# A change to a kernel

A Trainium2 kernel in raw Bass. Each change is traced through the code before it is run; then its result is given, and at the end why.

## The inputs

From the reference program:

~~~python
D_MODEL = 1024
BATCH = 1
SEQ = 256
DEPTH = 2
DEC_BATCH = 1
DEC_SEQ = 256
PAST_LEN = 128
PLE_DIM = 256
N_MIXERS = 2
N_MLA_LAYERS = (DEPTH + 1) // 2
N_GDN_LAYERS = DEPTH // 2
MLA_HEADS = 8
MLA_NOPE_DIM = 128
MLA_ROPE_DIM = 64
MLA_V_DIM = 128
MLA_Q_LORA = 256
MLA_KV_LORA = 128
MLA_IN_DIM = MLA_Q_LORA + MLA_KV_LORA + MLA_ROPE_DIM
ROPE_THETA = 10000.0
Q_BLOCK = 128
GDN_HEADS = 8
GDN_DK = 128
GDN_DV = 128
GDN_CONV = 5
GDN_CHUNK = 64
GDN_QKV_DIM = 2 * GDN_HEADS * GDN_DK + GDN_HEADS * GDN_DV
GDN_IN_DIM = GDN_QKV_DIM + GDN_HEADS * GDN_DV + 4 * GDN_HEADS
N_EXPERTS = 16
D_EXPERT = 1024
EC_CAPACITY_FACTOR = 2
NORM_EPS = 1e-6
kernel_name = 'hybrid_mla_gdn_ec_encoder'
~~~

The reference program's inputs, by name, type and shape:

~~~text
x_prompt: float32 [1, 256, 1024]
x_sample: float32 [1, 256, 1024]
p_prompt: float32 [2, 1, 256, 256]
p_sample: float32 [2, 1, 256, 256]
norm_mix_g: float32 [2, 1024]
norm_ffn_g: float32 [2, 1024]
norm_ple_g: float32 [2, 1024]
final_norm_g: float32 [1024]
mla_w_in: float32 [1, 1024, 448]
mla_q_norm_g: float32 [1, 256]
mla_w_qb: float32 [1, 256, 1536]
mla_kv_norm_g: float32 [1, 128]
mla_w_kvb: float32 [1, 128, 2048]
mla_w_out: float32 [1, 1024, 1024]
gdn_w_in: float32 [1, 1024, 4128]
gdn_conv_w: float32 [1, 5, 3072]
gdn_A_log: float32 [1, 2, 8]
gdn_dt_bias: float32 [1, 2, 8]
gdn_norm_g: float32 [1, 128]
gdn_w_out: float32 [1, 1024, 1024]
moe_w_router: float32 [2, 1024, 16]
moe_w_gate: float32 [2, 16, 1024, 1024]
moe_w_up: float32 [2, 16, 1024, 1024]
moe_w_down: float32 [2, 16, 1024, 1024]
ple_w_proj: float32 [2, 256, 1024]
ple_w_gate: float32 [2, 1024, 1024]
~~~

## The kernel

This version passes the check below. Parts that the changes do not touch are left out, as marked.

~~~python
from contextlib import ExitStack
import numpy as np
import concourse.bass as bass
from concourse import mybir
P = 128
F32 = mybir.dt.float32
U32 = mybir.dt.uint32
ALU = mybir.AluOpType
ACT = mybir.ActivationFunctionType
AX_X = mybir.AxisListType.X
D = 1024
KD = D // P
NS = 2
SEQ = 256
T = NS * SEQ
NJ = T // P
NT = SEQ // P
EPS = 1e-6
HEADS = 8
NOPE, ROPE, DV = 128, 64, 128
QL, KVL = 256, 128
LAT = QL + KVL + ROPE
SCALE = (NOPE + ROPE) ** -0.5
PLE = 256
NE = 16
FE = 1024
CAP = 2 * SEQ // NE
NSLOT = 8
SLOTW = 4096
HALF = 512
GRP = 4
NQ = NE // GRP
NTOK = NS * CAP
NPIECE = 6 * NE
LAYERS = range(2)
NBANK = 8
ROW_MIX, ROW_FFN, ROW_PLE, ROW_QN, ROW_KVN = 0, 16, 32, 48, 50
ROW_GDN = 51
NROWS = 52
GH = 8
CONV = 5
GQKV = 3 * D
LEVELS = 7
TRI_LE, TRI_GE, TRI_GT, TRI_LT = range(4)
F_G, F_BETA, F_NBETA, F_EG, F_BEG, F_KG, F_X, F_Y = range(8)
class Stage:
    def __init__(self, sem, name, n, readers, before=None):
        self.name, self.n, self.readers = name, n, readers
        self.filled = before.filled if before else sem(name + "_in_psum")
        self.read = before.read if before else {r: sem(f"{name}_read_{r}") for r in dict.fromkeys(readers)}
        self.past = before.past + before.n if before else 0
        self.past_read = {r: before.freed(max(i for i in range(before.n) if before.reader(i) == r))[1] if before else 0
                          for r in self.read}
        self.at = {}
    def full(self, count):
        return self.filled, self.past + count
    def reader(self, i):
        return self.readers[i % len(self.readers)]
    def freed(self, i):
        r = self.reader(i)
        per = self.readers.count(r)
        before = [x for x in range(i % len(self.readers)) if self.readers[x] == r]
        return self.read[r], self.past_read[r] + (i // len(self.readers)) * per + len(before) + 1
    def wait_read(self, eng, upto):
        need = {}
        for i in range(max(0, upto + 1 - len(self.readers)), upto + 1):
            s, c = self.freed(i)
            need[self.reader(i)] = (s, c)
        for s, c in need.values():
            eng.wait_ge(s, c)
class Ring:
    def __init__(self):
        self.order = []
    def add(self, stage, i):
        stage.at[i] = len(self.order)
        self.order.append((stage, i))
    def bank(self, stage, i):
        return stage.at[i] % NBANK
    def claim(self, pe, stage, i):
        at = stage.at[i] - NBANK
        if at >= 0:
            before, n = self.order[at]
            s, c = before.freed(n)
            pe.wait_ge(s, c)
def trunk_kernel(nc, x_prompt, x_sample, p_prompt, p_sample, norm_mix_g, norm_ffn_g, norm_ple_g,
# ... lines 86 to 89 left out
    with ExitStack() as ctx:
        def sb(name, shape, dt=F32):
            return ctx.enter_context(nc.sbuf_tensor(name, shape, dt))
        def sem(name):
            return ctx.enter_context(nc.semaphore(name))
        ring = sb("ring", [P, NSLOT, SLOTW])
        misc = sb("misc", [P, 6144])
        h = sb("h", [P, NJ, D])
        xn = sb("xn", [P, NJ, D])
        xt = sb("xt", [P, KD, T])
        work = sb("work", [P, D])
        ident = sb("ident", [P, P])
# ... lines 102 to 120 left out
        psum = ctx.enter_context(nc.psum_tensor("banks", [P, NBANK, HALF], F32))
        def slot(n, k, w):
            return ring[:, n, 0:k * w].rearrange("p (k w) -> p k w", k=k)
        lat = misc[:, 0:NJ * LAT].rearrange("p (j w) -> p j w", j=NJ)
# ... lines 125 to 146 left out
        afft = work[0:32, 64:320]
        topv = sb("topv", [32, CAP])
        topi = sb("topi", [32, CAP], U32)
        topf = sb("topf", [32, CAP])
        gcol = sb("gcol", [P, NQ, NS])
        spread = misc[0:32, 4096:5120].rearrange("p (a c) -> p a c", c=CAP)
        pin = misc[:, 0:1024].rearrange("p (j w) -> p j w", j=NJ)
        ptt = misc[:, 1024:2048].rearrange("p (k t) -> p k t", k=2)
        gate = misc[:, 2048:3072].rearrange("p (b w) -> p b w", b=2)
        prod = misc[:, 3072:4096].rearrange("p (b w) -> p b w", b=2)
        qkv = ring[:, 0:3, :].rearrange("p a w -> p (a w)").rearrange("p (c t) -> p c t", c=24)
        knat, vnat, znat = (slot(a, NJ, D).rearrange("p j (h w) -> p j h w", h=GH) for a in (3, 4, 5))
        pad = misc[:, 0:1040].rearrange("p (b s w) -> p b s w", b=2, s=NS)
        cacc = misc[:, 1040:2064].rearrange("p (b s w) -> p b s w", b=2, s=NS)
# ... lines 161 to 164 left out
        def lanes(buf):
            return [buf(s).rearrange("p (h w) -> p h w", h=4) for s in range(NS)]
# ... lines 167 to 174 left out
        banks = Ring()
        AV = ["act", "dve"]
        def stage(name, n, readers, add=True, before=None):
            st = Stage(sem, name, n, readers, before)
            if add:
                for i in range(n):
                    banks.add(st, i)
            return st
# ... lines 183 to 204 left out
        def gidx(r, s):
            return 2 * r + s
# ... lines 207 to 222 left out
        class Layer:
            pass
        def piece(kind, n, kh):
            if kind == "down":
                return (6 * n + 8 if n < NE - 1 else NPIECE - 2) + kh
            first = 6 * n - 2 if n else 0
            return first + (2 if kind == "up" else 0) + kh
        PER_LAYER = {"gather_in_psum": 4 * NQ, "gather_read_act": 2 * NQ, "gather_read_dve": 2 * NQ,
                     "w_used": NPIECE, "silu_done": NE, "hid_done": NE, "hid_t_in_psum": NE, "hid_t_done": NE,
                     "y_read_act": NE, "y_read_dve": NE, "scat_in_psum": 8 * NQ, "scat_free": 8 * NQ}
        moe_sem = {n: sem(n) for n in PER_LAYER}
        lay = []
        for l in range(2):
            L = Layer()
            lay.append(L)
            L.no = l
            L.rot = 3 * l
            prev = lay[0] if l else None
            if l == 1:
                s_xt1 = stage("xt", KD, AV, before=prev.s_pxt)
                s_ba = stage("gdn_ba", 1, ["dve"])
                s_cum = stage("decay_sums", 1, ["act"], add=False)
                s_qkv = stage("gdn_qkv", 24, ["act"], add=False)
# ... lines 246 to 269 left out
            L.s_at = stage("aff_t", 1, ["dve"], before=L.s_lg)
            L.s_gt = stage("top_t", 1, ["dve"], before=L.s_at)
            L.s_ib = stage("idx_rows", 2, ["dve"], before=L.s_gt)
            L.s_st = stage("scatter_t", 4, AV, before=prev and prev.s_st)
            L.done = {n: l * c for n, c in PER_LAYER.items()}
            L.s_pxt = stage("ple_xt", KD, AV, before=L.s_xt)
            L.s_ppt = stage("p_t", 2, ["dve"], before=prev and prev.s_ppt)
            L.s_pg = stage("ple_gate", 8, ["act"], add=False, before=prev and prev.s_pg)
            L.s_pp = stage("ple_proj", 8, ["dve"], add=False, before=prev and prev.s_pp)
            for i in range(8):
                banks.add(L.s_pg, i)
                banks.add(L.s_pp, i)
        vec_in, tab_in, x_in, out_done = sem("vec_in"), sem("tab_in"), sem("x_in"), sem("out_done")
        consts = sem("consts")
        act_link, dve_link, pool_link = sem("act_link"), sem("dve_link"), sem("pool_link")
        sq_done, sqrt_done, xn_done = sem("sq_done"), sem("sqrt_done"), sem("xn_done")
        loaded = [sem(f"slot{n}_loaded") for n in range(NSLOT)]
        p_in, ple_added = sem("p_in"), sem("ple_added")
        soft_max_done, prob_done, prob_scaled = sem("row_max_done"), sem("prob_done"), sem("prob_scaled")
        lat_norm, rope_k, rope_q = sem("lat_norm"), sem("rope_k"), sem("rope_q")
        soft_e, soft_n = sem("router_exp"), sem("router_softmax")
        top_done, spread_done, onehot_done, gcol_done = sem("top_done"), sem("spread_done"), sem("onehot_done"), sem("gcol_done")
        gdn_in, alog_in = sem("w_ba_in"), sem("alog_in")
        conv_done, silu_q, sq16, rt_done, qk_done = (sem(x) for x in ("conv_done", "qkv_silu", "qk_squares", "qk_sqrt", "qk_scaled"))
# ... lines 294 to 301 left out
        use = {}
        count = [0] * NSLOT
        def take(key, n):
            count[n] += 1
            use[key] = (loaded[n], 16 * count[n])
        for n, key in enumerate(["w_lat", "w_qb", "w_kvb", "w_mo0", "w_mo1"]):
            take(key, n)
        for l in range(2):
            lay[l].base = list(count)
            for n in range(NSLOT):
                count[n] += NPIECE // NSLOT
            for n, key in enumerate([f"ple_g0{l}", f"ple_g1{l}", f"ple_p{l}"]):
                take(key, (lay[l].rot + n) % NSLOT)
            if l == 0:
                for u in range(8):
                    take(f"gdn_in{u}", 6 + u % 2)
                take("gdn_out0", 2)
        expert_w = {"gate": moe_w_gate, "up": moe_w_up, "down": moe_w_down}
        def wait_use(eng, key):
            s, c = use[key]
            eng.wait_ge(s, c)
# ... lines 323 to 325 left out
        def _(sp):
            for s, x in enumerate((x_prompt, x_sample)):
                sp.dma_start(h[:, NT * s:NT * s + NT, :],
                             x[0].rearrange("(j p) d -> p j d", p=P)).then_inc(x_in, 16)
            sp.wait_ge(vec_in, 16 * 7)
            sp.dma_start(w_lat, mla_w_in[0].rearrange("(k p) n -> p k n", p=P)).then_inc(loaded[0], 16)
            sp.dma_start(w_qb, mla_w_qb[0].rearrange("(k p) n -> p k n", p=P)).then_inc(loaded[1], 16)
            sp.dma_start(w_kvb, mla_w_kvb[0]).then_inc(loaded[2], 16)
            wo = mla_w_out[0].rearrange("(k p) n -> p k n", p=P)
            for f in range(2):
                sp.dma_start(w_mo[f], wo[:, :, f * HALF:(f + 1) * HALF]).then_inc(loaded[3 + f], 16)
            def load_piece(l, m):
                if m < 4:
                    kind, n = ("gate", "up")[m // 2], 0
                elif m >= NPIECE - 2:
                    kind, n = "down", NE - 1
                else:
                    n = (m - 4) // 6 + 1
                    kind = ("gate", "up", "down")[(m - 4) % 6 // 2]
                    n -= kind == "down"
                kh = m % 2
                slot_n = (m + lay[l].rot) % NSLOT
                src = expert_w[kind][l, n].rearrange("(a p k) n -> p a k n", a=2, k=4)
                sp.dma_start(slot(slot_n, 4, D), src[:, kh, :, :]).then_inc(loaded[slot_n], 16)
            for l in LAYERS:
                if l == 1:
                    sp.wait_ge(moe_sem["w_used"], NPIECE)
                    wi = gdn_w_in[0].rearrange("(k p) n -> p k n", p=P)
                    sp.dma_start(wba[:, :, :], wi[:, :, 4 * D:4 * D + 32]).then_inc(gdn_in, 16)
                    for u in range(8):
                        if u >= 2:
                            v = u - 2
                            sp.wait_ge(*(s_qkv.full(4 * v + 4) if v < 6 else s_z.full(4 * (v - 5))))
                        sp.dma_start(slot(6 + u % 2, KD, HALF), wi[:, :, u * HALF:(u + 1) * HALF]).then_inc(loaded[6 + u % 2], 16)
                    wo = gdn_w_out[0].rearrange("(k p) n -> p k n", p=P)
                    sp.wait_ge(*s_z.full(8))
                    sp.dma_start(gw_out[1], wo[:, :, HALF:D]).then_inc(gdn_out1_in, 16)
                    sp.wait_ge(*s_vt.full(GH))
                    sp.dma_start(gw_out[0], wo[:, :, 0:HALF]).then_inc(loaded[2], 16)
                L = lay[l]
                if l == 0:
                    frees = [s_lat.full(NJ), s_qr.full(NJ), s_sc.full(16), s_mo.full(8), s_mo.full(8),
                             s_sc.full(16), s_sc.full(16), s_ot.full(16)]
                else:
                    frees = [s_av.freed(15)] * NSLOT
                    frees[5] = (gated, NJ)
                    frees[2] = s_go.full(8)
                for m in range(NSLOT):
                    sp.wait_ge(*frees[(m + L.rot) % NSLOT])
                    load_piece(l, m)
                for m in range(NSLOT, NPIECE):
                    sp.wait_ge(moe_sem["w_used"], m - NSLOT + 1 + L.done["w_used"])
                    load_piece(l, m)
                wg = ple_w_gate[l].rearrange("(k p) n -> p k n", p=P)
                for f in range(2):
                    sp.wait_ge(moe_sem["w_used"], NPIECE - NSLOT + f + 1 + L.done["w_used"])
                    n = (L.rot + f) % NSLOT
                    sp.dma_start(slot(n, KD, HALF), wg[:, :, f * HALF:(f + 1) * HALF]).then_inc(loaded[n], 16)
                sp.wait_ge(moe_sem["w_used"], NPIECE - NSLOT + 3 + L.done["w_used"])
                n = (L.rot + 2) % NSLOT
                sp.dma_start(slot(n, 2, D), ple_w_proj[l].rearrange("(k p) n -> p k n", p=P)).then_inc(loaded[n], 16)
                sp.wait_ge(moe_sem["w_used"], piece("up", NE - GRP - 1, 1) + 1 + L.done["w_used"])
                for s, x in enumerate((p_prompt, p_sample)):
                    sp.dma_start(pin[:, NT * s:NT * s + NT, :],
                                 x[l, 0].rearrange("(j p) d -> p j d", p=P)).then_inc(p_in, 16)
                if l == 1:
                    sp.wait_ge(moe_sem["scat_in_psum"], 8 * NQ + L.done["scat_in_psum"])
                    sp.dma_start(fg, final_norm_g.partition_broadcast(P)).then_inc(fg_in, 16)
            sp.wait_ge(out_ready, 4)
            for s, y in enumerate((y_prompt, y_sample)):
                sp.dma_start(y[0].rearrange("(j p) d -> p j d", p=P),
                             xn[:, NT * s:NT * s + NT, :]).then_inc(out_done, 16)
            sp.wait_ge(out_done, 32)
        @block.gpsimd
        def _(pool):
            n = [0]
            def link(ins):
                n[0] += 1
                ins.then_inc(pool_link, 1)
                pool.wait_ge(pool_link, n[0])
# ... lines 406 to 438 left out
                    def per_head(row, s):
                        return fac[:, row, NT * s + n, 8 * d + 4 * f:8 * d + 4 * f + 4].unsqueeze(2).to_broadcast([P, 4, P])
# ... lines 441 to 459 left out
        def norm_act(act, name, src, tag):
            i = norm_no[name]
            if i == 0:
                act.wait_ge(x_in, 32)
                act.wait_ge(consts, 1)
            prev = norms[i - 1] if i else None
            for j in range(NJ):
                if prev in ("mix0", "mix1"):
                    act.wait_ge(*(s_mo if prev == "mix0" else s_go).freed(2 * j + 1))
                elif prev in ("ffn0", "ffn1"):
                    act.wait_ge(moe_sem["scat_free"], 8 * NQ * int(prev[3]) + 8 * (NQ - 1) + 2 * j + 2)
                elif prev:
                    act.wait_ge(ple_added, 2 * NJ * int(prev[3]) + 2 * j + 2)
                act.activation(xn[:, j, :] if name[:3] == "ple" else work[:, :], h[:, j, :], ACT.Square,
                               accum_out=ss[:, j:j + 1]).then_inc(sq_done, 1)
                act.wait_ge(sq_done, 4 * i + j + 1)
            act.activation(rs[:, 0:NJ], ss[:, 0:NJ], ACT.Sqrt, bias=eps[:, :], scale=1.0 / D).then_inc(sqrt_done, 1)
        def gain(i):
            return gains[:, i:i + 1]
        def ffn_gain(i):
            return ffn_gains[:, i // 4, i % 4:i % 4 + 1]
        def xt_out(eng, which, st, row, from_=None):
            for k in range(KD):
                if st.reader(k) != which:
                    continue
                eng.wait_ge(*st.full(k + 1))
                src, dst, g = psum[:, banks.bank(st, k), :], xt[:, k, :], (from_ or gain)(row + k)
                if which == "act":
                    ins = eng.activation(dst, src, ACT.Copy, scale=g)
                else:
                    ins = eng.tensor_scalar(dst, src, g, None, ALU.mult)
                ins.then_inc(st.freed(k)[0], 1)
        @block.scalar
        def _(act):
            n = [0]
            def link(ins):
                n[0] += 1
                ins.then_inc(act_link, 1)
                act.wait_ge(act_link, n[0])
            def copy_out(st, i, dst, cols=HALF):
                act.wait_ge(*st.full(i + 1))
                act.activation(dst, psum[:, banks.bank(st, i), 0:cols], ACT.Copy).then_inc(st.freed(i)[0], 1)
# ... lines 502 to 599 left out
                def out(name, i, dst, func=ACT.Copy):
                    st = core[name]
                    act.wait_ge(*st.full(i + 1))
                    act.activation(dst, psum[:, banks.bank(st, i), :].rearrange("p (h w) -> p h w", h=4), func).then_inc(st.freed(i)[0], 1)
                def start_inverse():
                    for s in range(NS):
                        for b in (b_u[s], b_t[s]):
                            act.activation(b, ident[:, :].unsqueeze(1).to_broadcast([P, 4, P]), ACT.Copy).then_inc(ut_init, 1)
# ... lines 608 to 631 left out
            for l in LAYERS:
                if l == 1:
                    gdn_act()
                L = lay[l]
# ... lines 636 to 649 left out
                def gather_out(q):
                    for kp in (0, 2):
                        act.wait_ge(moe_sem["gather_in_psum"], 4 * q + kp + 1 + L.done["gather_in_psum"])
                        for k in (2 * kp, 2 * kp + 1):
                            src = psum[:, 6, (k % 2) * 256:(k % 2 + 1) * 256].rearrange("p (s e c) -> p s e c", s=NS, e=GRP)
                            dst = xg[:, q % 2, k, :, :].rearrange("p e (s c) -> p s e c", s=NS)
                            ins = act.activation(dst, src, ACT.Copy, scale=ffn_gain(8 * l + k))
                        ins.then_inc(moe_sem["gather_read_act"], 1)
                gather_out(0)
                for ex in range(NE + 1):
                    if ex < NE:
                        act.wait_ge(moe_sem["w_used"], piece("gate", ex, 1) + 1 + L.done["w_used"])
                        if ex:
                            act.wait_ge(moe_sem["hid_done"], ex + L.done["hid_done"])
                        act.activation(sg, psum[:, 2 * (ex % 2), :], ACT.Silu).then_inc(moe_sem["silu_done"], 1)
                    if ex:
                        act.wait_ge(moe_sem["hid_t_in_psum"], ex + L.done["hid_t_in_psum"])
                        act.activation(hid_t[:, (ex - 1) % 2, :, :], psum[:, 4, :].rearrange("p (k c) -> p k c", k=4),
                                       ACT.Copy).then_inc(moe_sem["hid_t_done"], 1)
                        if ex % GRP == 2 and ex // GRP + 1 < NQ:
                            gather_out(ex // GRP + 1)
                        act.wait_ge(moe_sem["w_used"], piece("down", ex - 1, 1) + 1 + L.done["w_used"])
                        i = (ex - 1) % GRP
                        for s in range(NS):
                            ins = act.activation(ybuf[32 * i:32 * i + 32, s, 0:HALF], psum[32 * s:32 * s + 32, 5, :], ACT.Copy)
                        ins.then_inc(moe_sem["y_read_act"], 1)
                    elif ex % GRP == 2:
                        gather_out(ex // GRP + 1)
                norm_act(act, f"ple{l}", None, 0)
                xt_out(act, "act", L.s_pxt, ROW_PLE + 8 * l)
                for i in range(8):
                    act.wait_ge(*L.s_pg.full(i + 1))
                    if i >= 2:
                        act.wait_ge(*L.s_pp.freed(i - 2))
                    act.activation(gate[:, i % 2, :], psum[:, banks.bank(L.s_pg, i), :],
                                   ACT.Sigmoid).then_inc(L.s_pg.freed(i)[0], 1)
            norm_act(act, "last", None, 0)
        @block.tensor
        def _(pe):
            def turn_xn(st, name):
                for k in range(KD):
                    banks.claim(pe, st, k)
                    for j in range(NJ):
                        if k == 0:
                            pe.wait_ge(xn_done, NJ * norm_no[name] + j + 1)
                        mm = pe.transpose(psum[:, banks.bank(st, k), j * P:(j + 1) * P],
                                          xn[:, j, k * P:(k + 1) * P], ident[:, :])
                    mm.then_inc(st.filled, 1)
            def product(st, i, lhs, rhs, n, cols, last=True):
                banks.claim(pe, st, i)
                for k in range(n):
                    mm = pe.matmul(psum[:, banks.bank(st, i), 0:cols], lhs(k), rhs(k), start=(k == 0), stop=(k == n - 1))
                mm.then_inc(st.filled, 1)
            pe.wait_ge(consts, 1)
            pe.wait_ge(vec_in, 16 * 7)
            pe.transpose(psum[:, banks.bank(s_vec, 0), 0:NROWS], rows[0:NROWS, :], ident[0:NROWS, 0:NROWS]).then_inc(s_vec.filled, 1)
            pe.transpose(psum[:, banks.bank(s_vec, 1), 0:CONV * 24], conv_rows, ident[0:CONV * 24, 0:CONV * 24]).then_inc(s_vec.filled, 1)
            turn_xn(s_xt0, "mix0")
            s_xt0.wait_read(pe, KD - 1)
# ... lines 709 to 713 left out
            for g in range(4):
                banks.claim(pe, s_lt, g)
                for j in range(NJ):
                    src = lat[:, j, g * P:(g + 1) * P] if g < 3 else krd[:, j, :]
                    mm = pe.transpose(psum[:, banks.bank(s_lt, g), j * P:(j + 1) * P], src, ident[:, :])
                mm.then_inc(s_lt.filled, 1)
            s_lt.wait_read(pe, 3)
            wait_use(pe, "w_qb")
# ... lines 722 to 820 left out
                def four(name, i, lhs, rhs, turn=False):
                    st = core[name]
                    banks.claim(pe, st, i)
                    for g in range(4):
                        o = psum[:, banks.bank(st, i), g * P:(g + 1) * P]
                        mm = pe.transpose(o, lhs(g), ident[:, :]) if turn else pe.matmul(o, lhs(g), rhs(g), start=True, stop=True)
                    mm.then_inc(st.filled, 1)
# ... lines 828 to 893 left out
            for l in LAYERS:
                if l == 1:
                    gdn_pe()
                L = lay[l]
# ... lines 898 to 904 left out
                for t in range(NT):
                    mm = pe.transpose(psum[0:32, banks.bank(L.s_at, 0), t * P:(t + 1) * P],
                                      aff[:, t, :, :].rearrange("p s e -> p (s e)"), ident[:, :])
                mm.then_inc(L.s_at.filled, 1)
                pe.wait_ge(top_done, l + 1)
                banks.claim(pe, L.s_gt, 0)
                pe.transpose(psum[0:32, banks.bank(L.s_gt, 0), 0:32], topv[:, :], ident[0:32, 0:32]).then_inc(L.s_gt.filled, 1)
                pe.wait_ge(spread_done, l + 1)
                for s in range(NS):
                    product(L.s_ib, s, lambda k: ones[0:32, :], lambda k: spread[:, 16 * s:16 * s + 16, :], 1, HALF)
                pe.wait_ge(onehot_done, 4 * (l + 1))
                for q in range(NQ):
                    banks.claim(pe, L.s_st, q)
                    for j in range(NJ):
                        mm = pe.transpose(psum[:, banks.bank(L.s_st, q), j * P:(j + 1) * P],
                                          oh[:, j, q * P:(q + 1) * P], ident[:, :])
                    mm.then_inc(L.s_st.filled, 1)
                L.s_st.wait_read(pe, 3)
                pe.wait_ge(gcol_done, l + 1)
                def gather(q):
                    for kp in range(4):
                        if q and kp < 2:
                            if q >= 2:
                                pe.wait_ge(moe_sem["scat_free"], 8 * (q - 1) + L.done["scat_free"])
                            else:
                                who = ("act", "dve")[kp]
                                pe.wait_ge(moe_sem["gather_read_" + who], 2 + L.done["gather_read_" + who])
                        if kp >= 2:
                            who = ("act", "dve")[kp % 2]
                            pe.wait_ge(moe_sem["gather_read_" + who], 2 * q + 1 + L.done["gather_read_" + who])
                        for k in range(2):
                            for s in range(NS):
                                o = psum[:, 6 + kp % 2, k * 256 + s * P:k * 256 + (s + 1) * P]
                                c0 = (2 * kp + k) * P
                                for t in range(NT):
                                    mm = pe.matmul(o, xn[:, NT * s + t, c0:c0 + P], oh[:, NT * s + t, q * P:(q + 1) * P],
                                                   start=(t == 0), stop=(t == NT - 1))
                        mm.then_inc(moe_sem["gather_in_psum"], 1)
                def unit_product(kind, n, bank, tokens):
                    for kh in range(2):
                        m = piece(kind, n, kh)
                        r = (m + L.rot) % NSLOT
                        pe.wait_ge(loaded[r], 16 * (L.base[r] + m // NSLOT + 1))
                        w = slot(r, 4, D)
                        for k in range(4):
                            for f in range(2):
                                mm = pe.matmul(psum[64 * f:64 * f + 64, bank, :], tokens(4 * kh + k), w[:, k, f * HALF:(f + 1) * HALF],
                                               start=(kh == 0 and k == 0), stop=(kh == 1 and k == 3))
                        mm.then_inc(moe_sem["w_used"], 1)
                def turn_hidden(n):
                    pe.wait_ge(moe_sem["hid_done"], n + 1 + L.done["hid_done"])
                    if n:
                        pe.wait_ge(moe_sem["hid_t_done"], n + L.done["hid_t_done"])
                    for ft in range(4):
                        mm = pe.transpose(psum[:, 4, ft * P:(ft + 1) * P], hid[:, ft * P:(ft + 1) * P], ident[:, :])
                    mm.then_inc(moe_sem["hid_t_in_psum"], 1)
                def scatter(q):
                    pe.wait_ge(moe_sem["y_read_act"], GRP * (q + 1) + L.done["y_read_act"])
                    pe.wait_ge(moe_sem["y_read_dve"], GRP * (q + 1) + L.done["y_read_dve"])
                    for g in range(8):
                        j, f = g // 2, g % 2
                        if g >= 2:
                            pe.wait_ge(moe_sem["scat_free"], 8 * q + g - 1 + L.done["scat_free"])
                        elif q < NQ - 1:
                            who = ("act", "dve")[g]
                            pe.wait_ge(moe_sem["gather_read_" + who], 2 * (q + 2) + L.done["gather_read_" + who])
                        else:
                            pe.wait_ge(moe_sem["scat_free"], 8 * q + L.done["scat_free"])
                        pe.matmul(psum[:, 6 + g % 2, :], sc[:, q, j, :], ybuf[:, j // NT, f * HALF:(f + 1) * HALF],
                                  start=True, stop=True).then_inc(moe_sem["scat_in_psum"], 1)
                gather(0)
                for ex in range(NE + 1):
                    if ex < NE:
                        q, i = ex // GRP, ex % GRP
                        if i == 0:
                            for who in ("act", "dve"):
                                pe.wait_ge(moe_sem["gather_read_" + who], 2 * (q + 1) + L.done["gather_read_" + who])
                        if ex >= 2:
                            pe.wait_ge(moe_sem["hid_done"], ex - 1 + L.done["hid_done"])
# ... lines 984 to 986 left out
                    if ex < NE:
                        unit_product("up", ex, 2 * (ex % 2) + 1, lambda k: xg[:, q % 2, k, i, :])
                        if i == 1 and q:
                            scatter(q - 1)
                        if i == 2 and q + 1 < NQ:
                            gather(q + 1)
                    if ex:
                        pe.wait_ge(moe_sem["hid_t_done"], ex + L.done["hid_t_done"])
                        if ex >= 2:
                            pe.wait_ge(moe_sem["y_read_act"], ex - 1 + L.done["y_read_act"])
                            pe.wait_ge(moe_sem["y_read_dve"], ex - 1 + L.done["y_read_dve"])
                        unit_product("down", ex - 1, 5, lambda k: hid_t[:, (ex - 1) % 2, k % 4, 64 * (k // 4):64 * (k // 4) + 64])
                scatter(NQ - 1)
                turn_xn(L.s_pxt, f"ple{l}")
                pe.wait_ge(p_in, 32 * (l + 1))
                for k in range(2):
                    banks.claim(pe, L.s_ppt, k)
                    for j in range(NJ):
                        mm = pe.transpose(psum[:, banks.bank(L.s_ppt, k), j * P:(j + 1) * P], pin[:, j, k * P:(k + 1) * P], ident[:, :])
                    mm.then_inc(L.s_ppt.filled, 1)
                L.s_pxt.wait_read(pe, KD - 1)
                L.s_ppt.wait_read(pe, 1)
                for key in (f"ple_g0{l}", f"ple_g1{l}", f"ple_p{l}"):
                    wait_use(pe, key)
                wp = slot((L.rot + 2) % NSLOT, 2, D)
                for i in range(8):
                    j, f = i // 2, i % 2
                    product(L.s_pg, i, lambda k: xt[:, k, j * P:(j + 1) * P], lambda k: slot((L.rot + f) % NSLOT, KD, HALF)[:, k, :], KD, HALF)
                    product(L.s_pp, i, lambda k: ptt[:, k, j * P:(j + 1) * P], lambda k: wp[:, k, f * HALF:(f + 1) * HALF], 2, HALF)
        @block.vector
        def _(dve):
            n = [0]
            def link(ins):
                n[0] += 1
                ins.then_inc(dve_link, 1)
                dve.wait_ge(dve_link, n[0])
            def norm(name):
                i = norm_no[name]
                dve.wait_ge(sqrt_done, i + 1 + (2 if i else 0))
                link(dve.reciprocal(rs[:, 24:24 + NJ], rs[:, 0:NJ]))
                for j in range(NJ):
                    dst, src = xn[:, j, :], h[:, j, :]
                    if name[:3] == "ffn":
                        dst = dst.rearrange("p (a k q) -> p a k q", a=2, k=4)
                        src = src.rearrange("p (a q k) -> p a k q", a=2, k=4)
                    dve.tensor_scalar(dst, src, rs[:, 24 + j:25 + j], None, ALU.mult).then_inc(xn_done, 1)
            def copy_out(st, i, dst, cols=HALF):
                dve.wait_ge(*st.full(i + 1))
                dve.tensor_copy(dst, psum[:, banks.bank(st, i), 0:cols]).then_inc(st.freed(i)[0], 1)
# ... lines 1036 to 1199 left out
                def bank4(name, i):
                    dve.wait_ge(core[name].filled, i + 1)
                    return psum[:, banks.bank(core[name], i), :].rearrange("p (h w) -> p h w", h=4)
                def done(name, i, ins):
                    ins.then_inc(core[name].freed(i)[0], 1)
# ... lines 1205 to 1207 left out
                    def per_head(row, s):
                        return fac[:, row, NT * s + n, 8 * d + 4 * f:8 * d + 4 * f + 4].unsqueeze(2).to_broadcast([P, 4, P])
                    def block(v, turned):
                        side = (d + turned) % 2
                        return blocks[:, 2 * v + side, :].unsqueeze(1).to_broadcast([P, 4, P])
# ... lines 1213 to 1285 left out
            for l in LAYERS:
                if l == 1:
                    gdn_dve()
                L = lay[l]
# ... lines 1290 to 1335 left out
                def gather_out(q):
                    for kp in (1, 3):
                        dve.wait_ge(moe_sem["gather_in_psum"], 4 * q + kp + 1 + L.done["gather_in_psum"])
                        for k in (2 * kp, 2 * kp + 1):
                            src = psum[:, 7, (k % 2) * 256:(k % 2 + 1) * 256].rearrange("p (s e c) -> p s e c", s=NS, e=GRP)
                            dst = xg[:, q % 2, k, :, :].rearrange("p e (s c) -> p s e c", s=NS)
                            ins = dve.tensor_scalar(dst, src, ffn_gain(8 * l + k), None, ALU.mult)
                        ins.then_inc(moe_sem["gather_read_dve"], 1)
                def scatter_add(q):
                    for g in range(8):
                        j, f = g // 2, g % 2
                        dve.wait_ge(moe_sem["scat_in_psum"], 8 * q + g + 1 + L.done["scat_in_psum"])
                        hv = h[:, j, f * HALF:(f + 1) * HALF]
                        dve.tensor_tensor(hv, hv, psum[:, 6 + g % 2, :], ALU.add).then_inc(moe_sem["scat_free"], 1)
                gather_out(0)
                for ex in range(NE + 1):
                    if ex < NE:
                        dve.wait_ge(moe_sem["w_used"], piece("up", ex, 1) + 1 + L.done["w_used"])
                        dve.wait_ge(moe_sem["silu_done"], ex + 1 + L.done["silu_done"])
                        dve.tensor_tensor(hid.rearrange("p (k q) -> p q k", k=4), sg.rearrange("p (q k) -> p q k", k=4),
                                          psum[:, 2 * (ex % 2) + 1, :].rearrange("p (q k) -> p q k", k=4),
                                          ALU.mult).then_inc(moe_sem["hid_done"], 1)
                        if ex % GRP == 1 and ex > GRP:
                            scatter_add(ex // GRP - 1)
                        if ex % GRP == 2 and ex // GRP + 1 < NQ:
                            gather_out(ex // GRP + 1)
                    if ex:
                        dve.wait_ge(moe_sem["w_used"], piece("down", ex - 1, 1) + 1 + L.done["w_used"])
                        i = (ex - 1) % GRP
                        for s in range(NS):
                            ins = dve.tensor_copy(ybuf[32 * i:32 * i + 32, s, HALF:D], psum[64 + 32 * s:96 + 32 * s, 5, :])
                        ins.then_inc(moe_sem["y_read_dve"], 1)
                scatter_add(NQ - 1)
                dve.wait_ge(moe_sem["scat_free"], 8 * NQ + L.done["scat_free"])
                norm(f"ple{l}")
                xt_out(dve, "dve", L.s_pxt, ROW_PLE + 8 * l)
                for k in range(2):
                    copy_out(L.s_ppt, k, ptt[:, k, :])
                for i in range(8):
                    j, f = i // 2, i % 2
                    dve.wait_ge(*L.s_pg.freed(i))
                    dve.wait_ge(*L.s_pp.full(i + 1))
                    dve.tensor_tensor(prod[:, i % 2, :], gate[:, i % 2, :], psum[:, banks.bank(L.s_pp, i), :],
                                      ALU.mult).then_inc(L.s_pp.freed(i)[0], 1)
                    dve.wait_ge(*L.s_pp.freed(i))
                    hv = h[:, j, f * HALF:(f + 1) * HALF]
                    dve.tensor_tensor(hv, hv, prod[:, i % 2, :], ALU.add).then_inc(ple_added, 1)
            norm("last")
            dve.wait_ge(fg_in, 16)
            dve.wait_ge(xn_done, NJ * len(norms))
            for j in range(NJ):
                dve.tensor_tensor(xn[:, j, :], xn[:, j, :], fg, ALU.mult).then_inc(out_ready, 1)
_ORDER = ['x_prompt', 'x_sample', 'p_prompt', 'p_sample', 'norm_mix_g', 'norm_ffn_g', 'norm_ple_g',
# ... lines 1389 to 1391 left out
def kernel(**inputs):
# ... lines 1393 to 1399 left out
    for name in _ORDER + list(tables):
        a = tables[name] if name in tables else np.ascontiguousarray(inputs[name])
        arrays[f"in_{name}"] = a
        args.append(nc.dram_tensor(f"in_{name}", a.shape, mybir.dt.from_np(a.dtype), kind="ExternalInput").ap())
    for name in ("y_prompt", "y_sample"):
        args.append(nc.dram_tensor(f"out_{name}", (1, SEQ, D), F32, kind="ExternalOutput").ap())
# ... lines 1406 to 1409 left out
~~~

## The check

Each version is built for the chip and then run in the instruction-level simulator with its race detector on. The run must end, and the outputs must be finite and agree with the reference within bounds. A version can fail by a data race, a semaphore race, a deadlock, NaN or inf, wrong values, a read of memory that it has not written, or a refusal by the build. The simulator fills memory that was never written with NaN and refuses most reads of bytes that still belong to an earlier tile.

## Change 1, to the kernel above

~~~diff
--- before.py
+++ after.py
@@ -32,6 +32,8 @@
 NQ = NE // GRP
 NTOK = NS * CAP
 NPIECE = 6 * NE
+NARROW = 60
+PPE = 10
 LAYERS = range(2)
 NBANK = 8
 ROW_MIX, ROW_FFN, ROW_PLE, ROW_QN, ROW_KVN = 0, 16, 32, 48, 50
@@ -150,8 +152,14 @@
         topf = sb("topf", [32, CAP])
         gcol = sb("gcol", [P, NQ, NS])
         spread = misc[0:32, 4096:5120].rearrange("p (a c) -> p a c", c=CAP)
-        pin = misc[:, 0:1024].rearrange("p (j w) -> p j w", j=NJ)
-        ptt = misc[:, 1024:2048].rearrange("p (k t) -> p k t", k=2)
+        def w_proj(l):
+            return ring[:, ple_slot(l, 0), 0:2048].rearrange("p (k w) -> p k w", k=2)
+        def pin(l):
+            return ring[:, ple_slot(l, 0), 2048:3072].rearrange("p (j w) -> p j w", j=NJ)
+        def ptt(l):
+            return ring[:, ple_slot(l, 0), 3072:4096].rearrange("p (k t) -> p k t", k=2)
+        def pp(l):
+            return ring[:, ple_slot(l, 1), :].rearrange("p (j w) -> p j w", j=NJ)
         gate = misc[:, 2048:3072].rearrange("p (b w) -> p b w", b=2)
         prod = misc[:, 3072:4096].rearrange("p (b w) -> p b w", b=2)
         qkv = ring[:, 0:3, :].rearrange("p a w -> p (a w)").rearrange("p (c t) -> p c t", c=24)
@@ -227,7 +235,18 @@
                 return (6 * n + 8 if n < NE - 1 else NPIECE - 2) + kh
             first = 6 * n - 2 if n else 0
             return first + (2 if kind == "up" else 0) + kh
-        PER_LAYER = {"gather_in_psum": 4 * NQ, "gather_read_act": 2 * NQ, "gather_read_dve": 2 * NQ,
+        def slot_of(l, m):
+            if m < NARROW:
+                return (m + 3 * l) % NSLOT
+            return ((4, 5, 6, 7, 0, 1)[(m - NARROW) % 6] + 3 * l) % NSLOT
+        def user_before(m):
+            return max(x for x in range(m) if slot_of(0, x) == slot_of(0, m))
+        def nth_load(l, m):
+            return sum(slot_of(l, x) == slot_of(l, m) for x in range(m + 1))
+        def ple_slot(l, n):
+            return (2 + n + 3 * l) % NSLOT
+        PER_LAYER = {"p_t_in_psum": 2, "p_t_read": 2, "pp_in_psum": 8, "pp_read": 8,
+                     "gather_in_psum": 4 * NQ, "gather_read_act": 2 * NQ, "gather_read_dve": 2 * NQ,
                      "w_used": NPIECE, "silu_done": NE, "hid_done": NE, "hid_t_in_psum": NE, "hid_t_done": NE,
                      "y_read_act": NE, "y_read_dve": NE, "scat_in_psum": 8 * NQ, "scat_free": 8 * NQ}
         moe_sem = {n: sem(n) for n in PER_LAYER}
@@ -236,7 +255,6 @@
             L = Layer()
             lay.append(L)
             L.no = l
-            L.rot = 3 * l
             prev = lay[0] if l else None
             if l == 1:
                 s_xt1 = stage("xt", KD, AV, before=prev.s_pxt)
@@ -273,18 +291,13 @@
             L.s_st = stage("scatter_t", 4, AV, before=prev and prev.s_st)
             L.done = {n: l * c for n, c in PER_LAYER.items()}
             L.s_pxt = stage("ple_xt", KD, AV, before=L.s_xt)
-            L.s_ppt = stage("p_t", 2, ["dve"], before=prev and prev.s_ppt)
-            L.s_pg = stage("ple_gate", 8, ["act"], add=False, before=prev and prev.s_pg)
-            L.s_pp = stage("ple_proj", 8, ["dve"], add=False, before=prev and prev.s_pp)
-            for i in range(8):
-                banks.add(L.s_pg, i)
-                banks.add(L.s_pp, i)
+            L.s_pg = stage("ple_gate", 8, ["act"], before=prev and prev.s_pg)
         vec_in, tab_in, x_in, out_done = sem("vec_in"), sem("tab_in"), sem("x_in"), sem("out_done")
         consts = sem("consts")
         act_link, dve_link, pool_link = sem("act_link"), sem("dve_link"), sem("pool_link")
         sq_done, sqrt_done, xn_done = sem("sq_done"), sem("sqrt_done"), sem("xn_done")
         loaded = [sem(f"slot{n}_loaded") for n in range(NSLOT)]
-        p_in, ple_added = sem("p_in"), sem("ple_added")
+        ple_added, ple_mult = sem("ple_added"), sem("ple_mult")
         soft_max_done, prob_done, prob_scaled = sem("row_max_done"), sem("prob_done"), sem("prob_scaled")
         lat_norm, rope_k, rope_q = sem("lat_norm"), sem("rope_k"), sem("rope_q")
         soft_e, soft_n = sem("router_exp"), sem("router_softmax")
@@ -308,10 +321,12 @@
             take(key, n)
         for l in range(2):
             lay[l].base = list(count)
-            for n in range(NSLOT):
-                count[n] += NPIECE // NSLOT
-            for n, key in enumerate([f"ple_g0{l}", f"ple_g1{l}", f"ple_p{l}"]):
-                take(key, (lay[l].rot + n) % NSLOT)
+            for m in range(NPIECE):
+                count[slot_of(l, m)] += 1
+            for key, n in ((f"ple_p{l}", 0), (f"ple_g0{l}", 2), (f"ple_g1{l}", 3)):
+                take(key, ple_slot(l, n))
+            count[ple_slot(l, 0)] += 2
+            use[f"ple_p{l}"] = (loaded[ple_slot(l, 0)], 16 * count[ple_slot(l, 0)])
             if l == 0:
                 for u in range(8):
                     take(f"gdn_in{u}", 6 + u % 2)
@@ -344,7 +359,7 @@
                     kind = ("gate", "up", "down")[(m - 4) % 6 // 2]
                     n -= kind == "down"
                 kh = m % 2
-                slot_n = (m + lay[l].rot) % NSLOT
+                slot_n = slot_of(l, m)
                 src = expert_w[kind][l, n].rearrange("(a p k) n -> p a k n", a=2, k=4)
                 sp.dma_start(slot(slot_n, 4, D), src[:, kh, :, :]).then_inc(loaded[slot_n], 16)
             for l in LAYERS:
@@ -371,23 +386,23 @@
                     frees[5] = (gated, NJ)
                     frees[2] = s_go.full(8)
                 for m in range(NSLOT):
-                    sp.wait_ge(*frees[(m + L.rot) % NSLOT])
+                    sp.wait_ge(*frees[slot_of(l, m)])
                     load_piece(l, m)
                 for m in range(NSLOT, NPIECE):
-                    sp.wait_ge(moe_sem["w_used"], m - NSLOT + 1 + L.done["w_used"])
+                    if m == NARROW + 6:
+                        sp.wait_ge(moe_sem["w_used"], NARROW - 1 + L.done["w_used"])
+                        n = ple_slot(l, 0)
+                        sp.dma_start(w_proj(l), ple_w_proj[l].rearrange("(k p) n -> p k n", p=P)).then_inc(loaded[n], 16)
+                        for s, x in enumerate((p_prompt, p_sample)):
+                            sp.dma_start(pin(l)[:, NT * s:NT * s + NT, :],
+                                         x[l, 0].rearrange("(j p) d -> p j d", p=P)).then_inc(loaded[n], 16)
+                    sp.wait_ge(moe_sem["w_used"], user_before(m) + 1 + L.done["w_used"])
                     load_piece(l, m)
                 wg = ple_w_gate[l].rearrange("(k p) n -> p k n", p=P)
                 for f in range(2):
-                    sp.wait_ge(moe_sem["w_used"], NPIECE - NSLOT + f + 1 + L.done["w_used"])
-                    n = (L.rot + f) % NSLOT
+                    sp.wait_ge(moe_sem["w_used"], NPIECE - 6 + f + 1 + L.done["w_used"])
+                    n = ple_slot(l, 2 + f)
                     sp.dma_start(slot(n, KD, HALF), wg[:, :, f * HALF:(f + 1) * HALF]).then_inc(loaded[n], 16)
-                sp.wait_ge(moe_sem["w_used"], NPIECE - NSLOT + 3 + L.done["w_used"])
-                n = (L.rot + 2) % NSLOT
-                sp.dma_start(slot(n, 2, D), ple_w_proj[l].rearrange("(k p) n -> p k n", p=P)).then_inc(loaded[n], 16)
-                sp.wait_ge(moe_sem["w_used"], piece("up", NE - GRP - 1, 1) + 1 + L.done["w_used"])
-                for s, x in enumerate((p_prompt, p_sample)):
-                    sp.dma_start(pin[:, NT * s:NT * s + NT, :],
-                                 x[l, 0].rearrange("(j p) d -> p j d", p=P)).then_inc(p_in, 16)
                 if l == 1:
                     sp.wait_ge(moe_sem["scat_in_psum"], 8 * NQ + L.done["scat_in_psum"])
                     sp.dma_start(fg, final_norm_g.partition_broadcast(P)).then_inc(fg_in, 16)
@@ -655,6 +670,11 @@
                             dst = xg[:, q % 2, k, :, :].rearrange("p e (s c) -> p s e c", s=NS)
                             ins = act.activation(dst, src, ACT.Copy, scale=ffn_gain(8 * l + k))
                         ins.then_inc(moe_sem["gather_read_act"], 1)
+                def project_out(part):
+                    for i in range(4 * part, 4 * part + 4):
+                        act.wait_ge(moe_sem["pp_in_psum"], i + 1 + L.done["pp_in_psum"])
+                        act.activation(pp(l)[:, i // 2, (i % 2) * HALF:(i % 2 + 1) * HALF], psum[:, 6 + i % 2, :],
+                                       ACT.Copy).then_inc(moe_sem["pp_read"], 1)
                 gather_out(0)
                 for ex in range(NE + 1):
                     if ex < NE:
@@ -668,6 +688,9 @@
                                        ACT.Copy).then_inc(moe_sem["hid_t_done"], 1)
                         if ex % GRP == 2 and ex // GRP + 1 < NQ:
                             gather_out(ex // GRP + 1)
+                        if ex == PPE + 2:
+                            project_out(0)
+                            project_out(1)
                         act.wait_ge(moe_sem["w_used"], piece("down", ex - 1, 1) + 1 + L.done["w_used"])
                         i = (ex - 1) % GRP
                         for s in range(NS):
@@ -680,7 +703,7 @@
                 for i in range(8):
                     act.wait_ge(*L.s_pg.full(i + 1))
                     if i >= 2:
-                        act.wait_ge(*L.s_pp.freed(i - 2))
+                        act.wait_ge(ple_mult, 8 * l + i - 1)
                     act.activation(gate[:, i % 2, :], psum[:, banks.bank(L.s_pg, i), :],
                                    ACT.Sigmoid).then_inc(L.s_pg.freed(i)[0], 1)
             norm_act(act, "last", None, 0)
@@ -943,8 +966,8 @@
                 def unit_product(kind, n, bank, tokens):
                     for kh in range(2):
                         m = piece(kind, n, kh)
-                        r = (m + L.rot) % NSLOT
-                        pe.wait_ge(loaded[r], 16 * (L.base[r] + m // NSLOT + 1))
+                        r = slot_of(l, m)
+                        pe.wait_ge(loaded[r], 16 * (L.base[r] + nth_load(l, m)))
                         w = slot(r, 4, D)
                         for k in range(4):
                             for f in range(2):
@@ -965,6 +988,8 @@
                         j, f = g // 2, g % 2
                         if g >= 2:
                             pe.wait_ge(moe_sem["scat_free"], 8 * q + g - 1 + L.done["scat_free"])
+                        elif q == NQ - 2:
+                            pe.wait_ge(moe_sem["pp_read"], 7 + g + L.done["pp_read"])
                         elif q < NQ - 1:
                             who = ("act", "dve")[g]
                             pe.wait_ge(moe_sem["gather_read_" + who], 2 * (q + 2) + L.done["gather_read_" + who])
@@ -972,6 +997,29 @@
                             pe.wait_ge(moe_sem["scat_free"], 8 * q + L.done["scat_free"])
                         pe.matmul(psum[:, 6 + g % 2, :], sc[:, q, j, :], ybuf[:, j // NT, f * HALF:(f + 1) * HALF],
                                   start=True, stop=True).then_inc(moe_sem["scat_in_psum"], 1)
+                def ple_bank(i):
+                    if i >= 2:
+                        pe.wait_ge(moe_sem["pp_read"], i - 1 + L.done["pp_read"])
+                    else:
+                        pe.wait_ge(moe_sem["p_t_read"], i + 1 + L.done["p_t_read"])
+                    return 6 + i % 2
+                def turn_p():
+                    wait_use(pe, f"ple_p{l}")
+                    for k in range(2):
+                        who = ("act", "dve")[k]
+                        pe.wait_ge(moe_sem["gather_read_" + who], 2 * NQ + L.done["gather_read_" + who])
+                        for j in range(NJ):
+                            mm = pe.transpose(psum[:, 6 + k, j * P:(j + 1) * P], pin(l)[:, j, k * P:(k + 1) * P], ident[:, :])
+                        mm.then_inc(moe_sem["p_t_in_psum"], 1)
+                def project_p(part):
+                    pe.wait_ge(moe_sem["p_t_read"], 2 + L.done["p_t_read"])
+                    for i in range(4 * part, 4 * part + 4):
+                        j, f = i // 2, i % 2
+                        b = ple_bank(i)
+                        for k in range(2):
+                            mm = pe.matmul(psum[:, b, :], ptt(l)[:, k, j * P:(j + 1) * P], w_proj(l)[:, k, f * HALF:(f + 1) * HALF],
+                                           start=(k == 0), stop=(k == 1))
+                        mm.then_inc(moe_sem["pp_in_psum"], 1)
                 gather(0)
                 for ex in range(NE + 1):
                     if ex < NE:
@@ -990,29 +1038,26 @@
                             scatter(q - 1)
                         if i == 2 and q + 1 < NQ:
                             gather(q + 1)
+                        if ex == PPE + 1:
+                            turn_p()
+                        if ex == PPE + 2:
+                            project_p(1)
                     if ex:
                         pe.wait_ge(moe_sem["hid_t_done"], ex + L.done["hid_t_done"])
                         if ex >= 2:
                             pe.wait_ge(moe_sem["y_read_act"], ex - 1 + L.done["y_read_act"])
                             pe.wait_ge(moe_sem["y_read_dve"], ex - 1 + L.done["y_read_dve"])
                         unit_product("down", ex - 1, 5, lambda k: hid_t[:, (ex - 1) % 2, k % 4, 64 * (k // 4):64 * (k // 4) + 64])
+                        if ex == PPE + 1:
+                            project_p(0)
                 scatter(NQ - 1)
                 turn_xn(L.s_pxt, f"ple{l}")
-                pe.wait_ge(p_in, 32 * (l + 1))
-                for k in range(2):
-                    banks.claim(pe, L.s_ppt, k)
-                    for j in range(NJ):
-                        mm = pe.transpose(psum[:, banks.bank(L.s_ppt, k), j * P:(j + 1) * P], pin[:, j, k * P:(k + 1) * P], ident[:, :])
-                    mm.then_inc(L.s_ppt.filled, 1)
                 L.s_pxt.wait_read(pe, KD - 1)
-                L.s_ppt.wait_read(pe, 1)
-                for key in (f"ple_g0{l}", f"ple_g1{l}", f"ple_p{l}"):
+                for key in (f"ple_g0{l}", f"ple_g1{l}"):
                     wait_use(pe, key)
-                wp = slot((L.rot + 2) % NSLOT, 2, D)
                 for i in range(8):
                     j, f = i // 2, i % 2
-                    product(L.s_pg, i, lambda k: xt[:, k, j * P:(j + 1) * P], lambda k: slot((L.rot + f) % NSLOT, KD, HALF)[:, k, :], KD, HALF)
-                    product(L.s_pp, i, lambda k: ptt[:, k, j * P:(j + 1) * P], lambda k: wp[:, k, f * HALF:(f + 1) * HALF], 2, HALF)
+                    product(L.s_pg, i, lambda k: xt[:, k, j * P:(j + 1) * P], lambda k: slot(ple_slot(l, 2 + f), KD, HALF)[:, k, :], KD, HALF)
         @block.vector
         def _(dve):
             n = [0]
@@ -1359,6 +1404,10 @@
                             scatter_add(ex // GRP - 1)
                         if ex % GRP == 2 and ex // GRP + 1 < NQ:
                             gather_out(ex // GRP + 1)
+                        if ex == PPE + 1:
+                            for k in range(2):
+                                dve.wait_ge(moe_sem["p_t_in_psum"], k + 1 + L.done["p_t_in_psum"])
+                                dve.tensor_copy(ptt(l)[:, k, :], psum[:, 6 + k, :]).then_inc(moe_sem["p_t_read"], 1)
                     if ex:
                         dve.wait_ge(moe_sem["w_used"], piece("down", ex - 1, 1) + 1 + L.done["w_used"])
                         i = (ex - 1) % GRP
@@ -1369,15 +1418,13 @@
                 dve.wait_ge(moe_sem["scat_free"], 8 * NQ + L.done["scat_free"])
                 norm(f"ple{l}")
                 xt_out(dve, "dve", L.s_pxt, ROW_PLE + 8 * l)
-                for k in range(2):
-                    copy_out(L.s_ppt, k, ptt[:, k, :])
                 for i in range(8):
                     j, f = i // 2, i % 2
                     dve.wait_ge(*L.s_pg.freed(i))
-                    dve.wait_ge(*L.s_pp.full(i + 1))
-                    dve.tensor_tensor(prod[:, i % 2, :], gate[:, i % 2, :], psum[:, banks.bank(L.s_pp, i), :],
-                                      ALU.mult).then_inc(L.s_pp.freed(i)[0], 1)
-                    dve.wait_ge(*L.s_pp.freed(i))
+                    dve.wait_ge(moe_sem["pp_read"], i + 1 + L.done["pp_read"])
+                    dve.tensor_tensor(prod[:, i % 2, :], gate[:, i % 2, :], pp(l)[:, j, f * HALF:(f + 1) * HALF],
+                                      ALU.mult).then_inc(ple_mult, 1)
+                    dve.wait_ge(ple_mult, 8 * l + i + 1)
                     hv = h[:, j, f * HALF:(f + 1) * HALF]
                     dve.tensor_tensor(hv, hv, prod[:, i % 2, :], ALU.add).then_inc(ple_added, 1)
             norm("last")
~~~

### Trace

1. Hunks in order.
- Constants `NARROW = 60`, `PPE = 10`.
- `pin`, `ptt` move into ring slot `ple_slot(l, 0)`, beside `w_proj`, and `pp` takes `ple_slot(l, 1)`. `gate` and `prod` stay in misc.
- `slot_of`, `user_before`, `nth_load`, `ple_slot` are added, and `L.rot` goes. New semaphores: `p_t_in_psum`, `p_t_read`, `pp_in_psum`, `pp_read`.
- Stages `s_ppt` and `s_pp` go. `s_pg` joins the bank ring alone. `p_in` goes and `ple_mult` comes.
- Load counts per slot are recomputed.
- SP: piece loads wait on `user_before(m)`. Three PLE loads are issued before piece 66, and gate weights go to `ple_slot(l, 2 + f)`.
- ACT: `project_out(0)` and `project_out(1)` at `ex == PPE + 2`, and the gate wait uses `ple_mult`.
- PE: slot arithmetic, a new wait in `scatter(2)`, `turn_p` at ex 11, `project_p(0)` after the down product of ex 11, `project_p(1)` at ex 12 after up. The old projection tail is removed.
- DVE: two copies into `ptt` at ex 11, and a final product that reads `pp`.

2. Slots, layer 0. Pieces 58 and 59 use slots 2 and 3. From 60 the cycle is 4, 5, 6, 7, 0, 1, so 60→4, 65→1, 66→4, 90→4, 91→5, 95→1. Thus slots 2 and 3 see no piece after 59. Piece 64 follows user 56 and waits for 57; piece 66 follows user 60 and waits for 61; piece 95 follows 89 and waits for 90. Each matches the last reader of its slot. Layer 1 adds 3 to every slot: p data in 5, `pp` in 6, gates in 7 and 0.

3. Are the PLE loads early for slot 2? `sp.wait_ge(moe_sem["w_used"], NARROW - 1 + ...)` is 59, so piece 58 has been used. Slot 2 takes pieces 2, 10, ..., 58, which is 8 loads, and then three DMAs. `count[ple_slot(l, 0)] += 2` followed by the reassigned `use` makes the PE wait for all three. The Trainium skill (DMA page) warns that DMAs sharing a semaphore can satisfy an intermediate count early. Here the only wait on the group is for its full total, and piece 58's wait precedes their issue. That closes it.

4. Gate weights: `NPIECE - 6 + f + 1` is 91 and 92, after pieces 90 (slot 4) and 91 (slot 5). These agree with `ple_slot(l, 2)` = 4 and `ple_slot(l, 3)` = 5. Slot 4 has pieces 4, 12, ..., 52 (7) and 60, 66, ..., 90 (6), 13 in all, which `count[slot_of(l, m)] += 1` reproduces.

5. Banks 6 and 7 at ex 11. `gather(3)` runs at ex 10. `turn_p` waits for `gather_read_act` and `gather_read_dve` at 2 * NQ = 8, and both are met by `gather_out(3)` at ex 10 on ACT and DVE. Before that, `scatter(1)` ran at ex 9 and `gather(3)` waited for `scat_free` 16. The transposes therefore find both banks free. The transposes are fp32 into PSUM; the DVE copy out to SBUF is a legal read.

6. `ptt`: DVE at ex 11 waits for up(11), then for `p_t_in_psum` 1 and 2, copies banks 6 and 7, and raises `p_t_read` to 2. PE reaches `turn_p` straight after up(11), so this handshake makes progress. `wait_use(pe, "ple_p0")` needs loads that SP issues before piece 66, which is up(11)'s own first piece, so they are already issued.

7. Now `project_p(0)`, on PE at ex 11 after `unit_product("down", 10, ...)`. Its body runs i = 0..3:
- i = 0: `ple_bank(0)` needs `p_t_read` 1, writes bank 6, `pp_in_psum` = 1.
- i = 1: needs `p_t_read` 2, writes bank 7, `pp_in_psum` = 2.
- i = 2: `pe.wait_ge(moe_sem["pp_read"], i - 1 + ...)` needs `pp_read` 1.
Who raises `pp_read` at that point? Only `project_out` on ACT, under `if ex == PPE + 2`, which is ex 12.

8. What must ACT pass to get there? At the top of its iteration 12: `act.wait_ge(moe_sem["w_used"], piece("gate", ex, 1) + 1 + ...)`. `piece("gate", 12, 1)` = 6·12 − 2 + 0 + 1 = 71, so the wait is for 72. It then waits for `hid_done` 12, and, before the projection, for `hid_t_in_psum` 12, the transposes of hidden 11.

9. How far is `w_used` when PE stands at i = 2? Gates 0..11 give 24, ups 0..11 give 24 and downs 0..10 give 22, total 70. The check from piece numbers agrees: down(10) is 6·10 + 8 = 68 and 69, and the next, 70 and 71, are gate(12). Lines 984 to 986, which hold the gate product, are left out. Could they issue gate(12) already in iteration 11? Pieces are numbered in use order and the load waits treat `w_used` as that order: 70 and 71 come after 68 and 69. The printed wait `hid_done` ex − 1 just above also belongs to reusing bank 2 * (ex % 2) for gate(ex). So gate(12) belongs to iteration 12.

10. Is another route open? `w_used` is incremented only inside `unit_product` on PE, whose sequencer is held at the `pp_read` wait. ACT in iteration 11 has no `project_out`; it drains y of expert 10 and goes to iteration 12, where it stops at 72. Even with gate(12) issued earlier, `hid_t_in_psum` 12 would need `turn_hidden(11)`, which needs hidden 11 and the read of bank 4, and PE has not issued it by ex 11 if it follows the ordinary place. The cycle stands: PE waits for `pp_read` ≥ 1 from ACT, and ACT waits for `w_used` ≥ 72 from PE. DVE stops at up(12), and SP stops behind `w_used`.

11. The remaining places.
- `project_p(1)` at ex 12 waits for `pp_read` 3 to 6, which ACT could give after iteration 12's hidden copy.
- `scatter(2)` at ex 13 waits for `pp_read` 7 and 8, which are the last reads of banks 6 and 7 respectively.
- `pp` in slot 3 is written only after `pp_in_psum`, well past piece 59.
- `ple_mult` at 8l + i − 1 frees `gate[:, i % 2, :]` from product i − 2, as before.
- Whether an unprinted layer-1 instruction touches slots 3 to 5 before the layer-0 PLE ends cannot be judged here; it would come later than the stop.

12. Weighing. No race or bad read was found on the printed path up to ex 11 of layer 0. The wait in step 7 depends only on program order, so it is unmet on every schedule. Forecast: the run should stop in layer 0 with PE at the third projection product and ACT at the silu of expert 12, a deadlock.

Verdict before the run: it deadlocks (chance of passing: 3 in 100).

### Result

The version deadlocked.

~~~text
DeadlockException: Deadlock detected!
simulate(): machine quiescent with 21 timeline(s) still parked — deadlock:
  Core 0: PE waits for ACT, ACT waits for PE.
  Core 0: PE is stuck at I-3556 (Matmult, kernel.py:1020): pp_read (Sem126) is 0 and must be >= 1. ACT I-1008 (Activation, kernel.py:676) would add 1, but comes 3 instructions after I-1003, where ACT is stuck; 15 more instructions would add to it.
  Core 0: ACT is stuck at I-1003 (EventSemaphore, just before kernel.py:684): w_used (Sem130) is 70 and must be >= 72. PE I-3572 (Matmult, kernel.py:974) would add 1, but comes 13 instructions after I-3556, where PE is stuck; 121 more instructions would add to it.
  Core 0: DVE is stuck at I-9284 (EventSemaphore, just before kernel.py:1400): w_used (Sem130) is 70 and must be >= 74. PE I-3572 (Matmult, kernel.py:974) would add 1, but comes 13 instructions after I-3556, where PE is stuck; 121 more instructions would add to it.
  Core 0: PL is stuck at I-532 (EventSemaphore, just before kernel.py:459): factors (Sem224) is 0 and must be >= 1. DVE I-9435 (TensorTensor, kernel.py:1218) would add 1, but comes 88 instructions after I-9284, where DVE is stuck.
  Core 0: SP is stuck at I-217 (DMACopy, kernel.py:364):
~~~

## Trying a fix

Step 7 found this fault, and steps 8 to 10 close the cycle: the message's PE line has `pp_read` 0 against 1, its ACT line `w_used` 70 against 72. SP's line is cut. ACT must run `project_out(0)` before the wait for gate(12).

~~~diff
--- before.py
+++ after.py
@@ -690,5 +690,4 @@
                             gather_out(ex // GRP + 1)
                         if ex == PPE + 2:
-                            project_out(0)
                             project_out(1)
                         act.wait_ge(moe_sem["w_used"], piece("down", ex - 1, 1) + 1 + L.done["w_used"])
@@ -697,4 +696,6 @@
                             ins = act.activation(ybuf[32 * i:32 * i + 32, s, 0:HALF], psum[32 * s:32 * s + 32, 5, :], ACT.Copy)
                         ins.then_inc(moe_sem["y_read_act"], 1)
+                        if ex == PPE + 1:
+                            project_out(0)
                     elif ex % GRP == 2:
                         gather_out(ex // GRP + 1)
~~~

After y of expert 10, ACT needs only `pp_in_psum` 1 to 4, and PE gets `pp_read` 1 and 2. The second half starts on `pp_read` 3 and 4 and meets `project_out(1)` in iteration 12, before down(11). The counts keep their order in both layers. The remaining risk is a left-out tensor, such as `wba` or `fg`, lying in a ring slot that the PLE data now occupies; that would show as a race later. Chance of passing: 80 in 100.

The patched version passed the check.

The pass confirms that moving the first four copies ends the deadlock, and that neither layer showed a race or wrong values in the simulator; the patched version was not run on a chip. The patch cures the fault: no wait is dropped or added. One order changes: ACT now finishes `project_out(0)` before the silu of expert 12. The "must" of the try was too strict: with PE's order as it is, only the copies of products 0 and 1 have to come before the wait for gate(12), and moving `project_p(0)` on PE behind the up product of expert 12 would break the cycle too. The risk named for `wba` and `fg` rested on left-out lines, and the check reported nothing there.

## Why change 1 failed

The deciding rule comes from the code: a wait can be met only by an instruction that its setter can reach. Before the change the projection ran in the tail, where DVE's products freed its banks and no later expert's work stood between. A chip would hang as well: engines run their own streams and meet through semaphores, and the Trainium skill's page on debugging hangs lists unsatisfiable waits as a cause. Not run there.

The trace in hindsight. The forecast was right, and steps 7 to 9 decided it; they hold. Step 9 places gate(12) in iteration 12 by inference, because the gate product stands in left-out lines; the message settles it. Step 10's remark on an earlier gate(12) rested on the usual place of `turn_hidden(11)` and was not needed. The doubt about layer-1 users of slots 3 to 5 was not reached in the failing run; the pass of the patched version shows only that the simulator did not object.

To carry over. When PE work with bank-reuse waits is inserted into a software-pipelined loop, list for each such wait the loop iteration in which the releasing engine performs the read, and check that every wait that engine meets first can be met, directly or through other engines, without work that PE issues only after the bank-reuse wait.
